# A change to a kernel

A Trainium2 kernel in raw Bass. Each change is traced through the code before it is run; then its result is given, and at the end why.

## The inputs

From the reference program:

~~~python
D_MODEL = 2048
BATCH = 1
SEQ = 256
DEPTH = 1
GRID_W = 64
N_META = 16
EPS = 1e-6
NEG_INF = -1e30
NA_HEADS = 8
NA_HEAD_DIM = 128
NA_WIN_ROWS = 8
NA_WIN_COLS = 16
NA_COL_BLOCK = 16
NA_KEY_COLS = NA_COL_BLOCK + NA_WIN_COLS
MLA_HEADS = 8
MLA_Q_RANK = 512
MLA_KV_RANK = 256
MLA_NOPE_DIM = 128
MLA_ROPE_DIM = 64
MLA_V_DIM = 128
MLA_QK_DIM = MLA_NOPE_DIM + MLA_ROPE_DIM
ROPE_THETA = 10000.0
Q_BLOCK = 128
D_FF = 5632
CONV_W = 3
NA_WIDTH = NA_HEADS * NA_HEAD_DIM
MLA_WIDTH = MLA_HEADS * MLA_V_DIM
D_MIX = NA_WIDTH + MLA_WIDTH
IN_COLS = 3 * NA_WIDTH + MLA_Q_RANK + MLA_KV_RANK + MLA_ROPE_DIM
IN_SPLITS = [NA_WIDTH, 2 * NA_WIDTH, 3 * NA_WIDTH, 3 * NA_WIDTH + MLA_Q_RANK, 3 * NA_WIDTH + MLA_Q_RANK + MLA_KV_RANK]
CONV_WIDTH = 3
CONV_GROUPS = 8
D_CONV = D_MODEL // 2
HGRN_HEADS = 8
HGRN_DK = 128
HGRN_DV = (D_MODEL // 2) // HGRN_HEADS
D_HGRN_K = HGRN_HEADS * HGRN_DK
D_HGRN_V = HGRN_HEADS * HGRN_DV
CHUNK = 64
N_MOD = 6
D_IN = sum(SPLITS)
def setup_inputs(seed=0):
    out = dict(first_inputs(seed))
    for name, value in second_inputs(seed + 1).items():
        if name != "x":
            out[name + "_2"] = value
    return out
def setup_inputs(seed=0):
    import zlib
    import numpy as np
    out = dict(_drawn_inputs(seed))
    spreads = {}
    factors = {'conv_b': 8.0,
     'b_ada_2': 3.462,
     'norm_mix_g_2': 8.0,
     'lb_param_2': 39.951,
     'gnorm_g_2': 200.0,
     'norm_ffn_g_2': 64.0,
     'norm_final_g_2': 21.337}
    for name, (base, spread) in spreads.items():
        noise = np.random.default_rng([zlib.crc32(name.encode()), seed]).standard_normal(out[name].shape)
        drawn = base * np.exp(spread * noise) if base else spread * noise
        out[name] = __import__('jax').numpy.asarray(drawn.astype(out[name].dtype))
    for name, factor in factors.items():
        out[name] = (out[name] * factor).astype(out[name].dtype)
    return out
~~~

## The kernel

This version passes the check below. Parts that the changes do not touch are left out, as marked.

~~~python
from contextlib import ExitStack
import numpy as np
import concourse.bass as bass
from concourse import mybir
F32 = mybir.dt.float32
F32R = mybir.dt.float32r
ALU = mybir.AluOpType
ACT = mybir.ActivationFunctionType
AX = mybir.AxisListType
P = 128
D = 2048
KD = D // P
META = 16
SEQ = 256
# ... lines 15 to 23 left out
SLAB = 2048
ROW_BYTES = 256
LEAD = 3
HID_PLANE = HALF * 256 + 64
# ... lines 28 to 76 left out
NR, NS = 3, 3
# ... lines 78 to 89 left out
        self.operand, self.t0, self.t1, self.tiles, self.banks = operand, t0, t1, tiles, banks
        self.slabs, self.use, self.done = [], [], 0
def make_plan():
    slabs, gemms, order = [], {}, []
    uses = [0] * 4
    parity = [0]
    def add(key, w, k0, nk, c0, ncols, operand, t0, t1, tiles=PAIR, banks=None):
        if banks is None:
            banks = ([0, 1], [2, 3])[parity[0]]
            parity[0] ^= 1
        banks = banks[:len(tiles)]
# ... lines 101 to 109 left out
        g.done = len(slabs)
# ... lines 111 to 116 left out
    for o in ORDER:
        p = int(o[1])
        if o[0] == "m":
            banks = ([0, 1, 2, 3], [2, 3, 0, 1])[parity[0]]
# ... lines 121 to 125 left out
    for n, k0, x in (("outb", 8, XB), ("outa", 0, X0)):
# ... lines 127 to 153 left out
SLABS, GEMMS, GEMM_ORDER = make_plan()
def ticks(nk):
    return {c for c in range(nk) if (c + 1) * 4 % nk == 0 or c == nk - 1}
class Lanes:
# ... lines 158 to 180 left out
    def pump(self, everything=True):
        if everything:
            self.step(self.slow)
        self.step(self.quick)
# ... lines 185 to 199 left out
    for _ in range(n):
        yield
def emit(gen):
    for _ in gen:
# ... lines 204 to 243 left out
def build(nc, A, out):
    ctx = ExitStack()
    with ctx:
# ... lines 247 to 259 left out
        def sem(name):
            return ctx.enter_context(nc.semaphore(name))
        raw = [sb(f"raw{i}", [P, SLAB]) for i in range(NR)]
        wh_off = cursor[0]
        wh = [sb(f"wh{i}", [P, SLAB], F32R) for i in range(NS)]
        assert (cursor[0] - wh_off) % ROW_BYTES == 0
        wl = [sb(f"wl{i}", [P, SLAB], F32R) for i in range(NS)]
        xoff = cursor[0]
        xx = sb("xx", [P, 2, KD, T], F32R)
        xs, _ = at("xs", [P, 2, (KD + 1) * SEQ], F32R, row_home(xoff, wh_off))
        hoff = cursor[0]
        H = sb("H", [P, KD, T])
# ... lines 272 to 280 left out
        rstd = sb("rstd", [P, T])
# ... lines 282 to 287 left out
        ps = [ctx.enter_context(nc.psum_tensor(f"ps{i}", [P, 512], F32)) for i in range(8)]
        PX = ps[4:8]
# ... lines 290 to 315 left out
        out_a, _ = at("out_a", [P, 8, T], F32, hoff)
        out_b, _ = at("out_b", [P, 8, T], F32, hoff + 8 * T * 4)
# ... lines 318 to 320 left out
        raw_in, _ = at("raw_in", [P, 2, KD, T], F32R, limit // 32 * 32 - 8 * KD * T)
        ffn_home = row_home(arena, wh_off)
        raw_ffn = [at(f"raw_ffn{i}", [P, 2, 8, T], F32R, ffn_home + (2 * SEQ + 64 + i * HID_PLANE) * 4)[0] for i in range(2)]
        raw_mix, _ = at("raw_mix", [P, 2, 6, T - Q0], F32R, ffn_home + 2 * HID_PLANE * 4)
# ... lines 325 to 339 left out
        masks32, _ = at("masks32", [P, nmask], F32, oo_home)
# ... lines 341 to 354 left out
        def moving(g, h, k):
            return led(LED[g.operand], h, k) if g.operand in LED else OPERAND[g.operand][:, h, k, g.t0:g.t1]
# ... lines 357 to 401 left out
        def done(key):
            return GEMMS[key].done
# ... lines 404 to 413 left out
        def raw_shift(n, h):
# ... lines 415 to 420 left out
            return [(x, y.unsqueeze(2).to_broadcast([P, k, META - Q0])) for x, y, k in zip(parts, cols, (m, KD - m))]
        def root_of(n):
            return ssq["b"] if n == N_B else rstd
# ... lines 424 to 427 left out
        def shared_free(n, i):
            g = GEMMS[RAW_LAST[n]]
            if i % 8 == 7:
                return s_slab, g.slabs[i // 8] + 1
# ... lines 432 to 435 left out
        def last_use(key, j):
            g = GEMMS[key]
            return s_bank[g.banks[j]], g.use[j]
# ... lines 439 to 443 left out
        s_hi, s_lo, s_slab = sem("slab_hi_split"), sem("slab_lo_split"), sem("slab_multiplied")
        s_part = sem("first_head_multiplied")
        s_bank = [sem(f"bank_read{b}") for b in range(4)]
        s_pa, s_pm, s_pd, s_pp = (sem(f"pair_{n}") for n in ("act_squared", "dve_squared", "added", "summed"))
        s_rs, s_rr = sem("root_taken"), sem("rstd_ready")
# ... lines 449 to 476 left out
        s_bd, s_be = sem("bound_steps"), sem("bound_exps")
        s_gca, s_gcd, s_silu = sem("conv_begun"), sem("conv_left"), sem("gate_activated")
        s_hidh, s_hidl = sem("hidden_hi"), sem("hidden_lo")
        s_mkl, s_mkp = sem("masks_landed"), sem("masks_ready")
        s_sig, s_hf = sem("hgrn_sigmoid"), sem("hgrn_forget")
        s_hpe, s_hact, s_hdve = sem("hgrn_pe"), sem("hgrn_act"), sem("hgrn_dve")
        s_ohh, s_ohl, s_och, s_ocl = (sem(n) for n in ("hgrn_out_hi", "hgrn_out_lo", "conv_out_hi", "conv_out_lo"))
# ... lines 484 to 489 stand in the diff
            return na_sets[head // 2 % 2][j]
        def set_of(p):
            return hsets[p % 2]
        def keys_na(j):
            return T if j < 2 else META
        def key_tiles(nk):
            return [t for t in range(3) if KT[t][0] < nk]
        def sync_program(sp):
            hT = A["hT"].rearrange("(c p) t -> p c t", p=P)
            bias_at = {done(("na", p, 2)) + 2: p for p in range(4)}
            bias_n = [0, 0]
            def load_bias(p):
                rpb, mb = spread, A["na_meta_bias"]
                for j in range(2):
# ... lines 504 to 508 left out
                    for r in range(4):
                        src = bass.AP(tensor=rpb.tensor, offset=rpb.offset + head * GRID * ROW + (3 - r) * 31 + 15,
                                      ap=[[ROW - 1, GRID], [31, 4], [1, GRID]])
                        dst = na_bias[j][64 * (r % 2):64 * (r % 2) + 64, r // 2, META:T].rearrange("p (a b) -> p a b", a=4)
                        sp.dma_start(dst, src).then_inc(s_bias[j], 16)
# ... lines 514 to 517 left out
            for i, (w, kw, _, n, c0, ncols) in enumerate(SLABS):
                if i in bias_at:
                    load_bias(bias_at[i])
                if i == done((1, "down", 1, 7)) + 3:
                    sp.wait_ge(s_slab, done((1, "down", 1, 7)))
                    sp.dma_start(masks32[:, :], A["masks"]).then_inc(s_mkl, 16)
                if i >= NR:
                    sp.wait_ge(s_lo, 2 * (i - NR) + 2)
                view = A[w].rearrange("(c p) n -> p c n", p=P)[:, kw:kw + n, c0:c0 + ncols]
                sp.dma_start(raw[i % NR][:, 0:n * ncols].rearrange("p (c n) -> p c n", c=n), view).then_inc(s_raw[i % NR], 16)
# ... lines 528 to 531 left out
            for q in range(4):
                if q < 3:
                    sp.wait_ge(s_fd, q + 1)
# ... lines 535 to 538 left out
        def tensor_program(pe):
            lanes = Lanes()
            ada_done = [0]
            def gemm_raw(n, key, sums=None):
                g = GEMMS[key]
                t0, t1 = RAW_T0[n], RAW_T1[n]
                if key == ("ckv", 0):
                    t0 = 0
                if key == (1, "up", 0, 0):
                    t0 = 16
                for j, b in enumerate(g.banks):
                    if g.use[j] > 1:
                        pe.wait_ge(s_bank[b], g.use[j] - 1)
                if NORM_SHIFT[n]:
                    pe.wait_ge(s_shl, 2 if n == N_MIX2 else 4)
                for i in g.slabs:
                    _, _, k0, nk, _, ncols = SLABS[i]
                    h = wh[i % NS][:, 0:nk * ncols].rearrange("p (c n) -> p c n", c=nk)
                    l = wl[i % NS][:, 0:nk * ncols].rearrange("p (c n) -> p c n", c=nk)
                    for c in range(nk):
                        k = k0 + c
                        if c == 0:
                            pe.wait_ge(s_lo, 2 * i + 1)
                        if c == nk // 2:
                            pe.wait_ge(s_lo, 2 * i + 2)
# ... lines 564 to 566 left out
                        xh, xl = raw_half(n, 0, k)[:, t0:t1], raw_half(n, 1, k)[:, t0:t1]
                        for j, (o, w) in enumerate(g.tiles):
                            dst = ps[g.banks[j]][0:w, 0:t1 - t0]
                            pe.matmul(dst, h[:, c, o:o + w], xh, start=(k == 0), stop=False)
                            pe.matmul(dst, h[:, c, o:o + w], xl, start=False, stop=False)
                            m = pe.matmul(dst, l[:, c, o:o + w], xh, start=False, stop=(k == KD - 1))
                        if c == nk - 1:
                            m.then_inc(s_slab, 1)
                        elif key == RAW_LAST[n] and k in RAW_SHARED[n]:
                            m.then_inc(s_passed, 1)
                        if c in ticks(nk):
                            lanes.pump(c == nk - 1 or c == nk // 2 - 1)
            def gemm(key, ready=None):
                g = GEMMS[key]
                n = g.t1 - g.t0
                for j, b in enumerate(g.banks):
                    if g.use[j] > 1:
                        pe.wait_ge(s_bank[b], g.use[j] - 1)
                for i in g.slabs:
                    _, _, k0, nk, _, ncols = SLABS[i]
                    last = i == g.slabs[-1]
                    h = wh[i % NS][:, 0:nk * ncols].rearrange("p (c n) -> p c n", c=nk)
                    l = wl[i % NS][:, 0:nk * ncols].rearrange("p (c n) -> p c n", c=nk)
                    for c in range(nk):
                        k = k0 + c
                        if c == 0:
                            pe.wait_ge(s_lo, 2 * i + 1)
                        if c == nk // 2:
                            pe.wait_ge(s_lo, 2 * i + 2)
                        if ready is not None:
                            ready(k)
                        end = last and c == nk - 1
                        for j, (o, w) in enumerate(g.tiles):
                            dst = ps[g.banks[j]][0:w, 0:n]
                            pe.matmul(dst, h[:, c, o:o + w], moving(g, 0, k), start=(k == 0), stop=False)
                            pe.matmul(dst, h[:, c, o:o + w], moving(g, 1, k), start=False, stop=False)
                            m = pe.matmul(dst, l[:, c, o:o + w], moving(g, 0, k), start=False, stop=end)
                            if c == nk - 1 and j == len(g.tiles) - 1:
# ... lines 605 to 610 stand in the diff
                (i,) = g.slabs
                _, _, _, nk, _, ncols = SLABS[i]
                h = wh[i % NS][:, 0:nk * ncols].rearrange("p (c n) -> p c n", c=nk)
                l = wl[i % NS][:, 0:nk * ncols].rearrange("p (c n) -> p c n", c=nk)
                for head in range(2):
                    for j in (2 * head, 2 * head + 1):
                        pe.wait_ge(s_bank[g.banks[j]], g.use[j] - 1)
                    for c in range(nk):
                        if head == 0 and c == 0:
                            pe.wait_ge(s_lo, 2 * i + 1)
                        if head == 0 and c == nk // 2:
                            pe.wait_ge(s_lo, 2 * i + 2)
                        if head == 0 and ready is not None:
                            ready(c)
                        for j in (2 * head, 2 * head + 1):
                            o, w = g.tiles[j]
                            dst = ps[g.banks[j]][0:w, 0:g.t1 - g.t0]
                            pe.matmul(dst, h[:, c, o:o + w], x[:, 0, c, g.t0:g.t1], start=(c == 0), stop=False)
                            pe.matmul(dst, h[:, c, o:o + w], x[:, 1, c, g.t0:g.t1], start=False, stop=False)
                            m = pe.matmul(dst, l[:, c, o:o + w], x[:, 0, c, g.t0:g.t1], start=False, stop=(c == nk - 1))
                        if c == nk - 1:
                            m.then_inc((s_part, s_slab)[head], 1)
                        if head == 1 and c in ticks(nk):
                            lanes.pump(c == nk - 1 or c == nk // 2 - 1)
# ... lines 635 to 641 left out
            def first_sums(n):
                for i in range(KD):
                    pe.wait_ge(s_f2, i + 1)
                    m = pe.matmul(PX[2][:, 0:T], ones, first[i][:, :], start=(i == 0), stop=(i == KD - 1))
                m.then_inc(s_fsum, 1)
            def pair_sums(n):
# ... lines 648 to 650 left out
                if n:
                    pe.wait_ge(s_rs, n)
                for i in range(pairs):
                    pe.wait_ge(s_pd, PAIR_BASE[n] + i + 1)
                    pe.matmul(PX[2][:, 0:m], ones, bufs[i % len(bufs)][0][:, 0:m], start=(i == 0), stop=(i == pairs - 1)).then_inc(s_pp, 1)
            def square_sums(n):
                m = T - (NORM_T0[n] if n < 8 else 16)
                who = "b" if n == N_B else "a"
                count, bufs, bank = SQ_COUNT[n], sq_bufs(n), PX[2]
                pe.wait_ge(s_rs, n)
# ... lines 661 to 674 left out
            def key_rope():
                yield from pause(2)
                pe.wait_ge(s_kr, 1)
                pe.matmul(PX[1][0:64, 0:T], C("rot", 64, 64), kpe[:, :], start=True, stop=True).then_inc(s_krp, 1)
# ... lines 679 to 683 left out
            def ada():
                yield from pause(ADA_LEAD)
                for i in range(24 * 16):
                    g, k = divmod(i, 16)
                    yield
                    if k == 15:
# ... lines 690 to 692 left out
                        for j in range(4):
                            m = pe.transpose(PX[3][:, 128 * j:128 * j + 128], ada_acc[:, 128 * j:128 * j + 128], ident)
# ... lines 695 to 697 left out
            def mod_until(g):
                while ada_done[0] < g:
                    lanes.pump()
            def rstds(lane):
                bank, k2, q2 = PX[lane], lane_r[lane], lane_p[lane]
                pe.matmul(bank[:, 0:T], ones, k2[:, :], start=True, stop=True)
                for j, (t, _) in enumerate(QT):
                    m = pe.matmul(bank[:, 400 + j:401 + j], q2[:, t:t + P], ones[:, 0:1], start=True, stop=True)
                m.then_inc(s_lpe[lane], 1)
            def attend(lane, ACT_EV, DVE_EV, n, v, qk, keys_of):
                bank, pb, ptb, pt2, vt = PX[lane], lane_p[lane], lane_pt[lane], lane_r[lane], lane_vt[lane]
                for j, (o, w) in enumerate(KT):
# ... lines 710 to 713 left out
                def scores(j):
                    o, w = QT[j]
                    for i, (l, r) in enumerate(qk):
# ... lines 717 to 723 left out
                for j, (o, w) in enumerate(QT):
                    nk = keys_of(j)
                    for _ in range(5):
# ... lines 727 to 745 left out
            def mla(j, p):
# ... lines 747 to 759 left out
                pe.matmul(PX[lane][0:64, 0:T - Q0], C("rot", 64), qr[:, Q0:T], start=True, stop=True).then_inc(s_lpe[lane], 1)
# ... lines 761 to 818 left out
            def ffn(b):
                for f in range(2):
                    for g in range(HALF // 2):
# ... lines 822 to 827 left out
                        elif f == 0 and g == 1:
# ... lines 829 to 832 left out
                            else:
                                lanes.resume("ada")
                        else:
                            gemm((b, "gate", f, g))
                            gemm((b, "up", f, g))
                    if b == 2 and f == 0:
                        mod_until(24)
# ... lines 840 to 846 stand in the diff
            def hgrn(p):
                bA, bB = PX[1], PX[2]
                S = set_of(p)
                hq, hi_, hk = S["q"], S["i"], S["k"]
                hA = hi_[:, :, :].rearrange("p a (b c) -> p (a b) c", b=2)
                for j in range(2):
                    pe.wait_ge(*(last_use(("i", p), j) if p else (s_fi, j + 1)))
                if p == 0:
                    pe.wait_ge(s_rs, N_MIX2 + 1)
# ... lines 856 to 940 left out
        def gpsimd_program(pool):
            lanes = Lanes()
            ada_done = [0]
            def gemm(key):
                for i in GEMMS[key].slabs:
                    nk = SLABS[i][3]
                    for c in sorted(ticks(nk)):
                        lanes.pump(c == nk - 1 or c == nk // 2 - 1)
            def norm_lows(n):
                t0 = NORM_T0[n]
                m = T - t0
# ... lines 952 to 1004 left out
            def na(j, p):
                pool.wait_ge(s_bias[j], 96 * (p + 1))
                pool.tensor_tensor(na_bias[j][:, :, META:T], na_bias[j][:, :, META:T],
                                   C("namask", 256).unsqueeze(1).to_broadcast([P, 2, 256]), ALU.add).then_inc(s_nab[j], 1)
                yield from pause(PAUSES[4])
                for _ in range(3):
# ... lines 1011 to 1034 left out
            def mod_until(g):
                while ada_done[0] < g:
                    lanes.pump()
# ... lines 1038 to 1078 left out
            def ffn(b):
                for f in range(2):
# ... lines 1081 to 1093 left out
                    for g in range(8):
                        gemm((b, "down", f, g))
# ... lines 1096 to 1125 left out
            for g in range(8):
                gemm(("wo", g))
                if g == 1:
                    lanes.resume("ada")
                for j in range(2):
                    squares(N_FFN2, 2 * g + j)
                if g == 4:
# ... lines 1133 to 1139 stand in the diff
                pool.tensor_tensor(x, x, rstd[:, 0:SEQ], ALU.mult).then_inc(s_fp, 1)
        def scalar_program(act):
            lanes = Lanes()
            halves = [0]
            def split(upto):
                while halves[0] < min(upto, 2 * len(SLABS)):
                    i, h = divmod(halves[0], 2)
                    nk, ncols = SLABS[i][3], SLABS[i][5]
                    part = slice((0, nk // 2)[h] * ncols, (nk // 2, nk)[h] * ncols)
                    if h == 0:
                        act.wait_ge(s_raw[i % NR], 16 * (i // NR + 1))
                        if i >= NS:
                            act.wait_ge(s_slab, i - NS + 1)
                    act.activation(wh[i % NS][:, part], raw[i % NR][:, part], ACT.Copy).then_inc(s_hi, 1)
                    halves[0] += 1
            def gemm(key):
                for i in GEMMS[key].slabs:
                    nk = SLABS[i][3]
                    split(2 * (i + 2) + 1)
                    for c in range(nk):
                        if c in ticks(nk):
                            lanes.pump(c == nk - 1 or c == nk // 2 - 1)
                        if c == nk // 2 - 1:
                            split(2 * (i + 3))
            def gemm_by_head(key, evict, held=()):
                (i,) = GEMMS[key].slabs
                nk = SLABS[i][3]
# ... lines 1167 to 1171 left out
                for c in range(nk):
                    if c == nk - 1:
                        if not lanes.reached(LAST_SCORES, *held):
                            lanes.pump()
# ... lines 1176 to 1179 left out
                    if c < nk and c in ticks(nk):
                        lanes.pump(c == nk - 1 or c == nk // 2 - 1)
# ... lines 1182 to 1186 left out
            def pair_squares(n):
                bufs = pair_bufs(n)
                m = T - NORM_T0[n]
                for i in range(NORM_CHUNKS[n] // 2):
                    if n == N_CQ and i == 0:
# ... lines 1192 to 1194 left out
                        act.wait_ge(s_slab, done(("ckv", 0)))
# ... lines 1196 to 1208 left out
            def raw_his(n, chunks):
                for i in chunks:
                    act.activation(raw_body(n, 0, i), raw_src(n, i), ACT.Copy, scale=norm_gain(n, i)).then_inc(s_rh, 1)
            def raw_shift_hi(n):
                act.wait_ge(s_mod, 4 if n == N_MIX2 else 16)
                for x, c in raw_shift(n, 0):
                    act.activation(x, c, ACT.Copy).then_inc(s_shh, 1)
            def root(n):
# ... lines 1217 to 1219 left out
                elif n in PAIR_BASE:
# ... lines 1221 to 1225 left out
                act.activation(root_of(n)[:, 0:m], PX[2][:, 0:m], ACT.Sqrt, bias=eps, scale=1.0 / (NORM_D[n] if n < 8 else D)).then_inc(s_rs, 1)
            def norm_his(n, slab_done):
                t0 = NORM_T0[n]
                m = T - t0
                count = NORM_CHUNKS[n]
                if slab_done:
                    act.wait_ge(s_slab, slab_done)
# ... lines 1233 to 1240 left out
                for i in range(count):
# ... lines 1242 to 1248 left out
                    else:
                        act.activation(h, x, ACT.Copy).then_inc(s_nh, 1)
# ... lines 1251 to 1276 left out
            def finish(n, slab_done, *after):
                while lanes.running(*after):
                    yield
                act.wait_ge(s_slab, slab_done)
                for i in range(8):
                    act.activation(norm_dst(n, 0, i), norm_src(n, i), ACT.Copy, scale=norm_gain(n, i)).then_inc(s_ah, 1)
# ... lines 1283 to 1286 left out
            def evac(key, j, w, dst, part=0):
                if part:
                    act.wait_ge(s_part, part)
                else:
                    act.wait_ge(s_slab, done(key))
                s, use = last_use(key, j)
                act.activation(dst, ps[GEMMS[key].banks[j]][0:w, 0:GEMMS[key].t1 - GEMMS[key].t0], ACT.Copy).then_inc(s, 1)
            def attend(lane, PE_EV, DVE_EV, n, dst, keys_of):
# ... lines 1295 to 1301 left out
                act.activation(vt[0:META, 2, :], bank[0:META, 256:384], ACT.Copy).then_inc(s_lact[lane], 1)
                yield from pause(PAUSES[0])
                for j, (o, w) in enumerate(QT):
# ... lines 1305 to 1320 left out
                    act.activation(pt2[0:META, o - Q0:o - Q0 + w], bank[0:META, 256:256 + w], ACT.Copy).then_inc(s_lact[lane], 1)
                    yield from pause(PAUSES[3])
                    yield MORE
                    if j == 2:
                        act.wait_ge(s_lpe[lane], event(PE_EV, "pv", n))
                        act.activation(dst, bank[:, 0:T - Q0], ACT.Copy).then_inc(s_lact[lane], 1)
# ... lines 1327 to 1334 left out
            def mla(j, p):
                lane, n, head = 2 + j, p, 2 * p + j
                sqa, sqb = lane_p[lane], lane_pt[lane][0:64, :, :].rearrange("p a b -> p (a b)")[:, 0:T]
                for dst, src, key, b in ((sqa[:, Q0:T], mla_q[j][:, Q0:T], "qup", 2 * j), (sqb[:, Q0:T], mla_qr[j][0:64, Q0:T], "qup", 2 * j + 1),
                                         (lane_r[lane][:, :], mla_k[j][:, :], "kvup", 2 * j)):
                    act.wait_ge(*last_use((key, p), b))
                    act.activation(dst, src, ACT.Square).then_inc(s_lact[lane], 1)
# ... lines 1342 to 1439 left out
            def final_gain(c):
                x = H[:, c, 16:T]
                act.wait_ge(s_sq["a"], SQ_ACT[8] + c + 1)
                act.activation(x, x, ACT.Copy, scale=V("fin_g", c)).then_inc(s_fa, 1)
            def ffn(b):
                gc_use = 2 * HALF * (b - 1)
                for f in range(2):
                    for g in range(HALF // 2):
# ... lines 1448 to 1459 left out
                        act.wait_ge(s_slab, done(gate))
                        for j in range(2):
# ... lines 1462 to 1474 left out
                            else:
                                s, _ = last_use(gate, j)
# ... lines 1477 to 1481 left out
                        for j in range(2):
                            u = first_use + j
                            act.wait_ge(*last_use(up, j))
                            if f == 1 and g == 0 and j == 0:
                                act.wait_ge(s_slab, done((b, "down", 0, 7)))
                            act.activation(led(hid, 0, 2 * g + j), gct[u % NGC][:, :], ACT.Copy).then_inc(s_hidh, 1)
                    for g in range(8):
                        gemm((b, "down", f, g))
                        for j in range(2):
                            if f == 1:
                                c = 2 * g + j
                                squares(N_MIX2 if b == 1 else 8, c, H[:, c, 16:T], *last_use((b, "down", 1, g), j))
# ... lines 1494 to 1503 left out
            lanes.start("norm", norm_his(N_FFN1, done(("outa", 7))), front=True)
            ffn(1)
            lanes.start("norm", norm_his(N_MIX2, 0), front=True)
            def hgrn(p):
                bA, bB = PX[1], PX[2]
                flat = lambda x: x[:, :, :].rearrange("p a b -> p (a b)")
                act.wait_ge(s_hpe, event(H_PE, "tr", p))
                act.activation(hvt[:, :, :], bA[:, :].rearrange("p (a b) -> p a b", a=4), ACT.Copy).then_inc(s_hact, 1)
# ... lines 1512 to 1516 left out
                act.activation(hB[:, :, :], bA[:, 0:256].rearrange("p (a b) -> p a b", a=2), ACT.Copy).then_inc(s_hact, 1)
# ... lines 1518 to 1520 left out
                act.activation(flat(hQ), bB[:, :], ACT.Copy).then_inc(s_hact, 1)
# ... lines 1522 to 1526 left out
                for n in range(2):
                    act.wait_ge(s_hdve, event(H_DVE, "mu", p))
                    act.activation(oo[:, 0, 2 * p + n, :], hQ[:, n, :], ACT.Copy).then_inc(s_ohh, 1)
                yield
            for p in range(4):
                for n in "qfig":
                    key = (n, p)
                    gemm(key)
                    act.wait_ge(s_slab, done(key))
                    if p >= 2 and n == "q":
                        act.wait_ge(s_ohl, 2 * (p - 2) + 2)
                    for j in range(2):
                        src, dst = ps[GEMMS[key].banks[j]][:, 0:SEQ], set_of(p)[n][:, j, :]
                        s, _ = last_use(key, j)
                        if p == 0 and n == "q":
                            act.wait_ge(*last_use(key, j))
                            act.activation(dst, ssq["ab"[j]][:, 0:SEQ], ACT.Sigmoid, bias=shift_of(j)).then_inc(s_sig, 1)
                        elif n == "i" and p:
                            act.activation(dst, src, ACT.Copy).then_inc(s, 1)
                        elif n == "i":
                            act.wait_ge(*last_use(key, j))
                            act.activation(dst, ssq["ab"[j]][:, 0:SEQ], ACT.Identity, bias=shift_of(4 + j)).then_inc(s_fi, 1)
                        elif p == 0 and n == "f":
                            act.wait_ge(*last_use(key, j))
                            act.activation(dst, ssq["ab"[j]][:, 0:SEQ], ACT.Sigmoid, bias=shift_of(2 + j)).then_inc(s_fs, 1)
                        elif n == "f":
                            act.activation(dst, src, ACT.Sigmoid).then_inc(s, 1)
                        else:
                            act.activation(dst, src, ACT.Sigmoid).then_inc(s_sig, 1)
                lanes.drain("hgrn")
                lanes.start("hgrn", hgrn(p), slow=True)
            for p in range(4):
                gemm(("ac", p))
                act.wait_ge(s_slab, done(("ac", p)))
                if p:
                    act.wait_ge(s_ocl, 2 * p)
                for j in range(2):
                    s, _ = last_use(("ac", p), j)
                    act.activation(cu[:, j, :], ps[GEMMS[("ac", p)].banks[j]][:, 0:SEQ], ACT.Copy).then_inc(s, 1)
                gemm(("ax", p))
                for j in range(2):
                    act.wait_ge(*last_use(("ax", p), j))
                    act.activation(cy[:, j, :], cu[:, j, :], ACT.Copy, scale=V("vw2", 2 * p + j)).then_inc(s_cy, 1)
# ... lines 1570 to 1572 left out
                for j in range(2):
                    act.wait_ge(*last_use(("ab", p), j))
                    act.activation(conv[:, 0, 2 * p + j, :], cy[:, j, :], ACT.Copy).then_inc(s_och, 1)
            lanes.drain("hgrn")
            sgbuf = [(cu, cy), (cu2, cy2)]
            def merged_split():
                for c in range(12):
                    yield
                    act.wait_ge(s_mg, c + 1)
                    act.activation(led(xs, 0, c), merged[:, c, :], ACT.Copy).then_inc(s_mgh, 1)
            for gs in [(g,) for g in range(6)] + [(6, 7)]:
                for g in gs:
                    if g >= 2:
                        act.wait_ge(s_mg, 2 * (g - 2) + 2)
                    for n, buf in zip(("ga", "gb"), sgbuf[g % 2]):
                        key = (n, g)
                        gemm(key)
                        act.wait_ge(s_slab, done(key))
                        if g == 0:
                            act.wait_ge(s_ocl, 8)
                        for j in range(2):
                            s, _ = last_use(key, j)
                            act.activation(buf[:, j, :], ps[GEMMS[key].banks[j]][:, 0:SEQ], ACT.Sigmoid).then_inc(s, 1)
                if len(gs) == 2:
                    act.wait_ge(s_slab, done(("gb", 7)))
# ... lines 1598 to 1602 left out
            for c in range(12, KD):
                act.wait_ge(s_mg, c + 1)
                act.activation(led(xs, 0, c), merged[:, c, :], ACT.Copy).then_inc(s_mgh, 1)
# ... lines 1606 to 1610 left out
                    act.wait_ge(s_gain, 4)
                    raw_shift_hi(N_FFN2)
                raw_his(N_FFN2, RAW_LAG[N_FFN2].get(g, []))
                if g == 0:
                    ready_sqrt()
            lanes.start("norm", norm_his(N_FFN2, done(("wo", 7))), front=True)
            ffn(2)
# ... lines 1618 to 1623 stand in the diff
            ada_done = [0]
            def split(upto):
                while halves[0] < min(upto, 2 * len(SLABS)):
                    i, h = divmod(halves[0], 2)
                    nk, ncols = SLABS[i][3], SLABS[i][5]
                    part = slice((0, nk // 2)[h] * ncols, (nk // 2, nk)[h] * ncols)
                    dve.wait_ge(s_hi, halves[0] + 1)
                    dve.tensor_tensor(wl[i % NS][:, part], raw[i % NR][:, part], wh[i % NS][:, part].bitcast(F32), ALU.subtract).then_inc(s_lo, 1)
                    halves[0] += 1
            def gemm(key):
                for i in GEMMS[key].slabs:
                    nk = SLABS[i][3]
                    split(2 * (i + 2) + 1)
                    for c in range(nk):
                        if c in ticks(nk):
                            lanes.pump(c == nk - 1 or c == nk // 2 - 1)
                        if c == nk // 2 - 1:
                            split(2 * (i + 3))
# ... lines 1642 to 1670 left out
            def raw_shift_lo(n):
                dve.wait_ge(s_shh, 2 if n == N_MIX2 else 4)
                for (x, c), (h, _) in zip(raw_shift(n, 1), raw_shift(n, 0)):
                    dve.tensor_tensor(x, c, h.bitcast(F32), ALU.subtract).then_inc(s_shl, 1)
            def unscaled(key, j, width, dst, src0=0):
                s, _ = last_use(key, j)
                dve.tensor_tensor(dst, ps[GEMMS[key].banks[j]][:, src0:src0 + width], rstd[:, 0:width], ALU.mult).then_inc(s, 1)
            def keep_shift(key, j, to):
                dve.tensor_copy(shift_of(to), ps[GEMMS[key].banks[j]][:, 0:1]).then_inc(s_sv, 1)
            def reciprocal(n):
                m = T - (NORM_T0[n] if n < 8 else 16)
                dve.wait_ge(s_rs, n + 1)
                x = root_of(n)[:, 0:m]
                dve.reciprocal(x, x).then_inc(s_rr, 1)
            def query_out(g):
                dve.wait_ge(s_slab, done(("cq", g)))
                dve.wait_ge(s_rr, 1)
                for j in range(2):
                    s, _ = last_use(("cq", g), j)
                    dve.tensor_tensor(cq[:, 2 * g + j, Q0:T], ps[GEMMS[("cq", g)].banks[j]][:, 0:T - Q0], rstd[:, Q0:T], ALU.mult).then_inc(s, 1)
            def norm_scales(n):
                t0 = NORM_T0[n]
                m = T - t0
# ... lines 1694 to 1702 left out
                if n in RAW_NORMS:
                    yield from pause(ROOT_AT[n])
                    reciprocal(n)
# ... lines 1706 to 1708 left out
                dve.wait_ge(s_rr, n + 1)
# ... lines 1710 to 1712 left out
                for i in range(count):
# ... lines 1714 to 1718 left out
                    elif old >= 0:
                        dve.wait_ge(s_nlv, NORM_HALF[n] + old // 2 + 1)
                    x = nx_bufs(n)[i % len(nx_bufs(n))][:, 0:m]
                    dve.scalar_tensor_tensor(out=x, in0=norm_src(n, i), scalar=norm_gain(n, i), in1=rstd[:, 0:m], op0=ALU.mult, op1=ALU.mult).then_inc(s_nx, 1)
# ... lines 1723 to 1729 left out
            def latent():
                pair_squares(N_CQ)
                yield from pause(3)
                reciprocal(N_CQ)
# ... lines 1734 to 1737 left out
                reciprocal(N_CKV)
# ... lines 1739 to 1753 left out
            def scaled_out(key, j, n, i):
                s, _ = last_use(key, j)
# ... lines 1756 to 1758 left out
                dve.tensor_tensor(x, ps[GEMMS[key].banks[j]][:, 0:T - Q0], root_of(n)[:, 0:T - Q0], ALU.mult).then_inc(s, 1)
                dve.wait_ge(*last_use(key, j))
                return x
            def key_rope():
# ... lines 1763 to 1766 left out
                dve.tensor_tensor(lane_r[1][0:64, 0:T], PX[1][0:64, 0:T], sin, ALU.mult).then_inc(s_kr, 1)
# ... lines 1768 to 1770 left out
            def attend(lane, PE_EV, ACT_EV, DVE_EV, n, bias, keys_of):
# ... lines 1772 to 1775 left out
                for j, (o, w) in enumerate(QT):
# ... lines 1777 to 1793 left out
                    dve.reciprocal(cc[0:w, 2:3], cc[0:w, 1:2]).then_inc(s_ldve[lane], 1)
# ... lines 1795 to 1802 left out
            def rstds(lane, ACT_EV, n):
# ... lines 1804 to 1807 left out
                dve.reciprocal(r[:, :], r[:, :]).then_inc(s_ldve[lane], 1)
                dve.wait_ge(s_lact[lane], event(ACT_EV, "sq", n))
                dve.reciprocal(rq, rq).then_inc(s_ldve[lane], 1)
                yield MORE
            def mla(j, p):
# ... lines 1813 to 1824 left out
                dve.tensor_tensor(sqa[0:64, Q0:T], PX[lane][0:64, 0:T - Q0], sin[:, Q0:T], ALU.mult).then_inc(s_ldve[lane], 1)
# ... lines 1826 to 1843 left out
            def ada():
                yield from pause(ADA_LEAD)
                for i in range(24 * 16):
# ... lines 1847 to 1857 left out
                    if k == 15:
# ... lines 1859 to 1861 left out
                        dve.tensor_reduce(x, PX[3][:, :].rearrange("p (a b) -> p a b", a=4), AX.X, ALU.add).then_inc(s_asum, 1)
# ... lines 1863 to 1869 left out
            def gain_of(k, name, groups):
                dst = one_sc[:, 16 * k:16 * k + 16]
                dve.wait_ge(s_mod, groups)
                dve.tensor_scalar(dst, mod[:, 16 + 48 * k:32 + 48 * k], 1.0, None, ALU.add).then_inc(s_gain, 1)
                dve.wait_ge(s_gain, gains[0] + 1)
                dve.tensor_tensor(dst, dst, V(name, 0, 16), ALU.mult).then_inc(s_gain, 1)
                gains[0] += 2
            def residual(key, j, c, t0, scale=None, old=None):
                s, use = last_use(key, j)
                new = ps[GEMMS[key].banks[j]][:, 0:T - t0]
                dst = H[:, c, t0:T]
                old = dst if old is None else old
                if scale is None:
                    dve.tensor_tensor(dst, new, old, ALU.add).then_inc(s, 1)
                else:
                    dve.scalar_tensor_tensor(out=dst, in0=new, scalar=scale, in1=old, op0=ALU.mult, op1=ALU.add).then_inc(s, 1)
# ... lines 1886 to 1897 left out
            dve.wait_ge(s_slab, done(("ckv", 0)))
# ... lines 1899 to 1939 left out
            def bounds():
# ... lines 1941 to 1947 left out
                dve.reciprocal(lbs, lbs).then_inc(s_bd, 1)
# ... lines 1949 to 1952 left out
            for g in range(8):
# ... lines 1954 to 1956 left out
                dve.wait_ge(s_slab, done(("outb", g)))
                dve.wait_ge(s_rr, N_B + 1)
# ... lines 1959 to 1967 left out
            for g in range(8):
                gemm(("outa", g))
                if g == 0:
# ... lines 1971 to 1973 left out
                    dve.wait_ge(s_rr, N_A + 1)
                dve.wait_ge(s_slab, done(("outa", g)))
# ... lines 1976 to 1982 left out
            def ffn(b):
                gc_use = 2 * HALF * (b - 1)
                for f in range(2):
                    for g in range(HALF // 2):
# ... lines 1987 to 1992 left out
                        if f == 0 and g < 2:
                            dve.wait_ge(s_slab, done(gate))
                            dve.wait_ge(s_rr, (N_FFN1 if b == 1 else N_FFN2) + 1)
# ... lines 1996 to 2004 left out
                        if b == 1:
                            for j in range(2):
                                u = first_use + j
                                n = HALF * f + 2 * g + j
                                gc, src = gct[u % NGC], ps[j]
                                s, _ = last_use(gate, j)
# ... lines 2011 to 2022 left out
                        dve.wait_ge(s_slab, done(up))
                        for j in range(2):
                            u = first_use + j
                            gc = gct[u % NGC]
                            s, _ = last_use(up, j)
                            if b == 1:
                                dve.wait_ge(s_silu, u + 1)
                            elif f == 0 and g < 2:
# ... lines 2031 to 2033 left out
                            if f == 0 and g == 0 and b == 1:
                                dve.tensor_tensor(gc[:, :], gc[:, :], rstd[:, 16 - Q0:T - Q0], ALU.mult).then_inc(s_gs, 1)
                                dve.wait_ge(s_gs, j + 1)
                            if f == 0 and g == 0 and b == 2:
                                x = ssq["ab"[j]][:, 0:SEQ]
                                keep_shift(up, j, 2 + j)
                                dve.tensor_tensor(x, ps[2 + j][:, META - Q0:T - Q0], rstd[:, 0:SEQ], ALU.mult).then_inc(s_gs, 1)
                                dve.wait_ge(s_gs, 2 + j + 1)
                                dve.wait_ge(s_sv, 8 + j + 1)
                                dve.scalar_tensor_tensor(out=gc[:, :], in0=x, scalar=shift_of(2 + j), in1=gc[:, :], op0=ALU.add, op1=ALU.mult).then_inc(s, 1)
                            else:
                                dve.tensor_tensor(gc[:, :], ps[2 + j][:, 0:256], gc[:, :], ALU.mult).then_inc(s, 1)
                            dve.wait_ge(s_hidh, u + 1)
                            dve.tensor_tensor(led(hid, 1, 2 * g + j), gc[:, :], led(hid, 0, 2 * g + j).bitcast(F32), ALU.subtract).then_inc(s_hidl, 1)
                    if b == 2 and f == 0:
# ... lines 2049 to 2061 stand in the diff
                            gain_of(0, "mix2_g", 8)
                            dve.wait_ge(s_gain, 2)
                        if b == 1 and f == 1:
                            if g == 1:
                                raw_shift_lo(N_MIX2)
                            raw_lows(N_MIX2, RAW_LAG[N_MIX2].get(g, []))
            lanes.start("norm", norm_scales(N_FFN1), front=True)
# ... lines 2069 to 2071 left out
            def hgrn(p):
                bA, bB = PX[1], PX[2]
# ... lines 2074 to 2080 left out
                def grow(lv):
# ... lines 2082 to 2086 left out
                    dve.tensor_tensor(Rv[:, :, 0, :], Rv[:, :, 0, :], Pv[:, :, 1, m - 1:m].to_broadcast([P, nb, m]), ALU.mult).then_inc(s_hdve, 1)
                    dve.wait_ge(s_hdve, at_event(f"gr{lv}"))
                    dve.tensor_tensor(Pv[:, :, 1, :], Pv[:, :, 1, :], Pv[:, :, 0, m - 1:m].to_broadcast([P, nb, m]), ALU.mult).then_inc(s_hdve, 1)
# ... lines 2090 to 2095 left out
                for lv in range(8):
# ... lines 2097 to 2113 left out
                    mk = lmask(lv).unsqueeze(1).to_broadcast([P, 4, P])
# ... lines 2115 to 2127 left out
                dve.reciprocal(flat(hR), flat(hR)).then_inc(s_hdve, 1)
# ... lines 2129 to 2143 left out
            for p in range(4):
                for n in "qfig":
                    key = (n, p)
                    gemm(key)
                    if p == 0 and n == "q":
                        dve.wait_ge(s_slab, done(key))
                        dve.wait_ge(s_rr, N_MIX2 + 1)
# ... lines 2151 to 2153 left out
                    if p == 0 and n == "f":
                        dve.wait_ge(s_slab, done(key))
# ... lines 2156 to 2159 left out
                    if p == 0 and n == "i":
                        dve.wait_ge(s_slab, done(key))
# ... lines 2162 to 2165 left out
                    for j in range(2):
                        d, src, c = set_of(p)[n][:, j, :], ps[GEMMS[key].banks[j]][:, 0:SEQ], 2 * p + j
                        s, use = last_use(key, j)
                        if n == "f":
                            dve.wait_ge(*((s, use) if p else (s_fs, j + 1)))
                            dve.tensor_scalar(d, d, oml[:, c:c + 1], lb[:, c:c + 1], ALU.mult, ALU.add).then_inc(s_hf, 1)
                        elif n == "q" and p == 0:
# ... lines 2173 to 2175 left out
                        elif n != "i":
# ... lines 2177 to 2181 left out
            for p in range(4):
                gemm(("ac", p))
                gemm(("ax", p))
                for j in range(2):
                    c = 2 * p + j
                    u, y = cu[:, j, :], cy[:, j, :]
                    s, _ = last_use(("ax", p), j)
                    dve.wait_ge(s_slab, done(("ax", p)))
                    dve.wait_ge(*last_use(("ac", p), j))
                    dve.tensor_tensor(u, ps[GEMMS[("ax", p)].banks[j]][:, 0:SEQ], u, ALU.mult).then_inc(s, 1)
# ... lines 2192 to 2196 left out
                dve.wait_ge(s_slab, done(("ab", p)))
                for j in range(2):
                    c = 2 * p + j
                    y = cy[:, j, :]
                    s, _ = last_use(("ab", p), j)
                    dve.wait_ge(s_cv, 2 * c + 2)
                    dve.tensor_tensor(y, ps[GEMMS[("ab", p)].banks[j]][:, 0:SEQ], y, ALU.mult).then_inc(s, 1)
# ... lines 2204 to 2215 left out
            for gs in [(g,) for g in range(6)] + [(6, 7)]:
# ... lines 2217 to 2222 left out
                for g in gs:
                    ga, gb = sgbuf[g % 2]
                    gemm(("ya", g))
                    dve.wait_ge(s_slab, done(("ya", g)))
                    for j in range(2):
                        c = 2 * g + j
                        s, _ = last_use(("ya", g), j)
                        dve.wait_ge(*last_use(("ga", g), j))
                        dve.tensor_tensor(merged[:, c, :], ps[GEMMS[("ya", g)].banks[j]][:, 0:SEQ], ga[:, j, :], ALU.mult).then_inc(s, 1)
                    gemm(("yb", g))
                    dve.wait_ge(s_slab, done(("yb", g)))
                    for j in range(2):
                        c = 2 * g + j
                        s, use = last_use(("yb", g), j)
                        dve.wait_ge(*last_use(("gb", g), j))
                        dve.tensor_tensor(gb[:, j, :], ps[GEMMS[("yb", g)].banks[j]][:, 0:SEQ], gb[:, j, :], ALU.mult).then_inc(s, 1)
                        dve.wait_ge(s, use)
# ... lines 2240 to 2244 left out
            for g in range(8):
# ... lines 2246 to 2248 left out
                dve.wait_ge(s_slab, done(("wo", g)))
# ... lines 2250 to 2252 left out
                    residual(("wo", g), j, c, 16, mod[:, 32 + c:33 + c])
                if g == 4:
                    mod_until(20)
                    gain_of(1, "ffn2_g", 20)
                    dve.wait_ge(s_gain, 4)
                if g == 5:
                    raw_shift_lo(N_FFN2)
# ... lines 2260 to 2271 stand in the diff
        scalar_program(nc.scalar)
        vector_program(nc.vector)
_WEIGHTS = ["w_in", "w_q_up", "w_kv_up", "w_out", "w_gate", "w_up", "w_down", "w_ada_2", "w_in_2", "w_conv_out_2",
            "w_hgrn_out_2", "w_o_2", "w_ffn_gate_2", "w_ffn_up_2", "w_ffn_down_2", "na_rpb", "na_meta_bias"]
def lay_out(inputs):
    a = {n: np.ascontiguousarray(inputs[n][0]) for n in _WEIGHTS}
    a["hT"] = np.ascontiguousarray(np.concatenate([inputs["meta_tokens"], inputs["x"][0]], 0).T)
# ... lines 2279 to 2288 left out
    flat = np.concatenate([np.asarray(rows[n]) for n, _ in VEC_ROWS])
# ... lines 2290 to 2308 left out
~~~

## The check

Each version is built for the chip and then run in the instruction-level simulator with its race detector on. The run must end, and the outputs must be finite and agree with the reference within bounds. A version can fail by a data race, a semaphore race, a deadlock, NaN or inf, wrong values, a read of memory that it has not written, or a refusal by the build. The simulator fills memory that was never written with NaN and refuses most reads of bytes that still belong to an earlier tile.

## Change 1, to the kernel above

~~~diff
--- before.py
+++ after.py
@@ -484,6 +484,7 @@
         s_cy, s_cv = sem("taps_begun"), sem("taps_added")
         s_mg, s_mgh, s_mgl = sem("merged_ready"), sem("merged_hi"), sem("merged_lo")
         s_fp, s_fa, s_fd, s_out = sem("final_pool"), sem("final_act"), sem("final_dve"), sem("out_written")
+        s_tile, s_fr = sem("last_product_first_tile"), sem("final_root_copied")
         ROW = 7 * 31
         spread = nc.dram_tensor("spread", [HEADS, GRID * ROW], F32).ap()
         def sets_of(head, j):
@@ -605,6 +606,31 @@
                                 m.then_inc(s_slab, 1)
                         if c in ticks(nk):
                             lanes.pump(c == nk - 1 or c == nk // 2 - 1)
+            def gemm_by_tile(key):
+                g = GEMMS[key]
+                for j, (o, w) in enumerate(g.tiles):
+                    pe.wait_ge(s_bank[g.banks[j]], g.use[j] - 1)
+                    for i in g.slabs:
+                        _, _, k0, nk, _, ncols = SLABS[i]
+                        h = wh[i % NS][:, 0:nk * ncols].rearrange("p (c n) -> p c n", c=nk)
+                        l = wl[i % NS][:, 0:nk * ncols].rearrange("p (c n) -> p c n", c=nk)
+                        for c in range(nk):
+                            k = k0 + c
+                            if j == 0 and c == 0:
+                                pe.wait_ge(s_lo, 2 * i + 1)
+                            if j == 0 and c == nk // 2:
+                                pe.wait_ge(s_lo, 2 * i + 2)
+                            end = i == g.slabs[-1] and c == nk - 1
+                            dst = ps[g.banks[j]][0:w, 0:g.t1 - g.t0]
+                            pe.matmul(dst, h[:, c, o:o + w], moving(g, 0, k), start=(k == 0), stop=False)
+                            pe.matmul(dst, h[:, c, o:o + w], moving(g, 1, k), start=False, stop=False)
+                            m = pe.matmul(dst, l[:, c, o:o + w], moving(g, 0, k), start=False, stop=end)
+                            if j == 1 and c == nk - 1:
+                                m.then_inc(s_slab, 1)
+                            elif end:
+                                m.then_inc(s_tile, 1)
+                            if j == 1 and c in ticks(nk):
+                                lanes.pump(c == nk - 1 or c == nk // 2 - 1)
             def gemm_by_head(key, ready=None):
                 g = GEMMS[key]
                 x = OPERAND[g.operand]
@@ -840,7 +866,10 @@
                     def hidden(k):
                         pe.wait_ge(s_hidl, 2 * HALF * (b - 1) + HALF * f + k + 1)
                     for g in range(8):
-                        gemm((b, "down", f, g), hidden if g == 0 else None)
+                        if (b, f, g) == (2, 1, 7):
+                            gemm_by_tile((b, "down", f, g))
+                        else:
+                            gemm((b, "down", f, g), hidden if g == 0 else None)
                         if b == 1 and f == 1 and g == 0:
                             mod_until(8)
             ffn(1)
@@ -1133,7 +1162,7 @@
                     mod_until(20)
             lanes.start("norm", norm_lows(N_FFN2), front=True)
             ffn(2)
-            pool.wait_ge(s_rr, 9)
+            pool.wait_ge(s_fr, 1)
             for c in range(12, KD):
                 x = H[:, c, 16:T]
                 pool.wait_ge(s_fa, c + 1)
@@ -1618,6 +1647,8 @@
             final_gain(14)
             root(8)
             final_gain(15)
+            act.wait_ge(s_rr, 9)
+            act.activation(rstd[:, 0:SEQ], PX[0][:, 0:SEQ], ACT.Copy).then_inc(s_fr, 1)
         def vector_program(dve):
             lanes = Lanes()
             halves = [0]
@@ -2049,13 +2080,16 @@
                         mod_until(24)
                     for g in range(8):
                         gemm((b, "down", f, g))
-                        dve.wait_ge(s_slab, done((b, "down", f, g)))
+                        if (b, f, g) != (2, 1, 7):
+                            dve.wait_ge(s_slab, done((b, "down", f, g)))
                         if b == 2:
                             dve.wait_ge(s_mod, 24)
                         for j in range(2):
                             c = 2 * g + j
                             if f == 1:
                                 dve.wait_ge(*last_use((b, "down", 0, g), j))
+                            if (b, f, g) == (2, 1, 7):
+                                dve.wait_ge(*((s_slab, done((b, "down", f, g))) if j else (s_tile, 1)))
                             residual((b, "down", f, g), j, c, 16, mod[:, 80 + c:81 + c] if b == 2 else None)
                         if b == 1 and f == 1 and g == 0:
                             mod_until(8)
@@ -2260,12 +2294,13 @@
                 raw_lows(N_FFN2, RAW_LAG[N_FFN2].get(g, []))
             lanes.start("norm", norm_scales(N_FFN2), front=True)
             ffn(2)
-            reciprocal(8)
+            dve.wait_ge(s_rs, 9)
+            dve.reciprocal(PX[0][:, 0:SEQ], rstd[:, 0:SEQ]).then_inc(s_rr, 1)
             dve.wait_ge(s_rr, 9)
             for q in range(3):
                 x = H[:, 4 * q:4 * q + 4, 16:T]
                 dve.wait_ge(s_fa, 4 * q + 4)
-                dve.tensor_tensor(x, x, rstd[:, 0:SEQ].unsqueeze(1).to_broadcast([P, 4, SEQ]), ALU.mult).then_inc(s_fd, 1)
+                dve.tensor_tensor(x, x, PX[0][:, 0:SEQ].unsqueeze(1).to_broadcast([P, 4, SEQ]), ALU.mult).then_inc(s_fd, 1)
         sync_program(nc.sync)
         tensor_program(nc.tensor)
         gpsimd_program(nc.gpsimd)
~~~

### Trace

1. The hunks in order.
 - Semaphores `s_tile` and `s_fr` are added.
 - PE gains `gemm_by_tile`: tile outer, slab inner, touching `wh`/`wl`, two product banks, `s_bank`, `s_lo`, `s_slab`, `s_tile`.
 - PE `ffn` uses it for `(2, 1, 7)` only.
 - Pool waits `s_fr >= 1` in place of `s_rr >= 9`, then reads `rstd`.
 - ACT, after `final_gain(15)`, waits `s_rr >= 9` and copies `PX[0][:, 0:SEQ]` into `rstd`.
 - DVE moves the last product's wait into the `j` loop: `s_tile` for j = 0, `s_slab` for j = 1.
 - DVE's last reciprocal goes from `rstd` to `PX[0]`, and the three final multiplies read `PX[0]`.

2. Slab residency in `gemm_by_tile`. Can tile 0 run through all slabs before any is released? D_FF = 5632 gives 44 chunks, and two halves of 22. At 256 columns, SLAB = 2048 holds 8 chunks, so 22 chunks need three slabs, such as 8, 8, 6. The split lines of `make_plan` are left out, but `g.slabs[i // 8]` elsewhere agrees with eight chunks a slab. Call the slabs a, a+1, a+2; with NS = 3 they take three different slots. ACT's split of a+2 waits `s_slab >= i - NS + 1` = a, meaning slabs 0..a-1 are multiplied, which precedes this product. This is the last product, so `min(upto, 2 * len(SLABS))` stops ACT from asking for a slot again. The raw loads need `s_lo >= 2*(i - NR) + 2`, which for a+2 is the split of a-1. No cycle arises.

3. Semaphore counts there. At j = 0, only `end` (last chunk of slab a+2) increments, through `elif end`, so `s_tile` becomes 1. At j = 1, each slab's last chunk increments `s_slab` once, three in all, as the plain `gemm` did. On tile 1 no `s_lo` wait is made, but PE passed both halves of every slab during tile 0. Each tile has its own bank and its own `start=(k == 0)`, so neither clears the other's has_written bits. The bank waits `g.use[j] - 1` match the earlier conditional ones. `hidden` was passed only at g = 0, so its absence at g = 7 drops nothing.

4. Lanes on PE. Could a pump now wait for something behind it in PE's own stream? Pumps occur only at j = 1, with the same ticks. A lane step that needs the square of chunk 14 depends on DVE's residual of tile 0, which needs `s_tile`; that increment was issued before any j = 1 matmul. A step that needs chunk 15 could only be reached at the end, and `m.then_inc(s_slab, 1)` stands before `lanes.pump(...)`. That keeps it live.

5. DVE's residual. For c = 14 it waits `last_use((2,"down",0,7),0)` and `s_tile >= 1`, then reads the first bank while PE may write the second. These are different banks, so the Trainium skill's collision rule for one bank × quadrant does not bite. For c = 15 it waits `s_slab` for the whole product. `old` is H, written by DVE's own residual of f = 0, whose bank semaphore is waited for. The ACT squares wait for the same `last_use` increments as before.

6. The final scale, first trip. `root(8)` writes `rstd` and raises `s_rs` to 9. DVE waits `s_rs, 9` and writes `PX[0][:, 0:256]`, 1024 bytes in one 2 KiB bank, fp32. A VectorE write of a 4-byte dtype into PSUM is legal. The multiply takes H from SBUF and only one input from PSUM, which is also legal. The width agrees: T - 16 = 256 = SEQ.

7. Earlier owners of `PX[0]`. The printed user is attention lane 0 in the first block. DVE has since waited on many `s_hi` and `s_slab` values raised by ACT and PE after that work, so the old accesses are ordered. The bank is written in full over the columns then read.

8. `rstd` reuse. Does ACT's copy overwrite `rstd` while DVE still reads it? DVE's reciprocal raises `s_rr` to 9 on completion, and ACT waits for 9. DVE's multiplies no longer name `rstd`. Pool reads it only after `s_fr >= 1`, raised by the copy. Chunks 12 to 15 are guarded by `s_fa >= c + 1`. Write-after-read and read-after-write on `rstd` are closed.

9. `PX[0]` after `s_rr` reaches 9. Two engines wait for that same value:
 - ACT: `act.wait_ge(s_rr, 9)`, then `act.activation(rstd[:, 0:SEQ], PX[0][:, 0:SEQ], ACT.Copy)`.
 - DVE: `dve.wait_ge(s_rr, 9)`, then at q = 0 `dve.wait_ge(s_fa, 4)`, then the multiply reading `PX[0][:, 0:SEQ]` over 128 partitions.

 Does `s_fa` order them? At q = 0 it asks for 4, at q = 1 for 8, at q = 2 for 12. All of these gains precede `root(8)` if the printed tail `final_gain(14)`, `root(8)`, `final_gain(15)` follows chunk order; in any case every gain is issued before ACT's copy, so no value of `s_fa` can stand for the copy. DVE has no wait on `s_fr`. ACT has no wait on `s_fd`. Hence the ACT read and all three DVE reads are unordered.

10. Is read beside read harmless? As bytes, yes. As a bank, no: the Trainium skill's PSUM page says ScalarE-read with VectorE-read on one bank × quadrant raises `PSUM_COLLISION`, and colliding readers mostly get wrong data. Both reads cover all four quadrants of one bank. The DVE multiply walks 4 × 256 = 1024 elements per partition, about 1.1 µs at one element per cycle, and three follow; ACT's copy of 256 elements starts from the same `s_rr` release or after `final_gain(15)`. Overlap is the ordinary schedule.

11. Other places. The first three outputs wait on `s_fd`, still incremented once per q. Space does not change. Two more semaphores are added; the total cannot be formed from the printed lines.

12. Weighing. The PE split, the residual order and the `rstd` handover hold. What remains is the unordered ScalarE and VectorE access to the bank of `PX[0]`. It involves only reads, so a detector that looks solely at bytes would let it by; taken as a bank conflict it is met at the first final multiply. The forecast is a PSUM bank conflict.

Verdict before the run: it fails with a data race (chance of passing: 37 in 100).

### Result

The version failed with a data race.

~~~text
PsumBankConflict: PSUM bank conflict (core 0): DVE READ(ps4) and the earlier Activation READ(ps4) both use PSUM bank 4, partitions 0-31, and nothing orders them: the earlier instruction is Activation instruction #1865 and engine DVE is only synchronized with Activation instructions through #1863.
Prior Instruction I-29718 : ACT Activation wait:S[rstd_ready]>=9 out=[dt.float32@rstd_70_set:[[272, 128], [1, 256]]] in=[dt.float32@ps4_set:[[512, 128], [1, 256]], 0, 1, 0] func=ActivationFunctionType.Copy  update:S[final_root_copied]++1
Current Instruction I-35444 : DVE TensorTensor wait:S[final_act]>=4 out=[dt.float32@H_60_set+16:[[4352, 128], [272, 4], [1, 256]]] in=[dt.float32@H_60_set+16:[[4352, 128], [272, 4], [1, 256]], dt.float32@ps4_set:[[512, 128], [0, 4], [1, 256]]] op=AluOpType.mult  update:S[final_dve]++1
~~~

## Trying a fix

Step 9 found it: ACT's copy #1865 into `rstd` and DVE's multiply at `s_fa >= 4` both read `ps4`, while DVE knows ACT only through #1863. The repair must order all three multiplies after that copy; `s_fr`, which the copy raises, supplies this with one wait.

~~~diff
--- before.py
+++ after.py
@@ -2298,4 +2298,5 @@
             dve.reciprocal(PX[0][:, 0:SEQ], rstd[:, 0:SEQ]).then_inc(s_rr, 1)
             dve.wait_ge(s_rr, 9)
+            dve.wait_ge(s_fr, 1)
             for q in range(3):
                 x = H[:, 4 * q:4 * q + 4, 16:T]
~~~

The copy completes before `s_fr` reaches 1, so each DVE read of `PX[0]` follows ACT's read of that bank. No cycle arises: the copy needs `s_rr` at 9, raised by the earlier reciprocal, and gains that need only residual results. Pool's wait on the same count is unaffected. No space or count changes. The remaining risk is a fault in the tail that this conflict hid, which looks small. Chance of passing: 93 in 100.

The patched version passed the check.

The run confirms that waiting for the copy clears the conflict, with nothing behind it; the patched version was not run on a chip. The patch cures the fault and keeps the whole change. It gives up the first multiply's overlap with the copy and with `final_gain(15)` ahead of it. Holding ACT's copy until `s_fd` is 3 would also order the reads, so the try's "must order all three multiplies after that copy" is too strong. The forecast's "need only residual results" is inexact: `final_gain` waits on `s_sq["a"]`. The lines that raise it are left out, so for those gains the absence of a cycle rests on the run.

## Why change 1 failed

The Trainium skill's PSUM page gives the rule: two engines' accesses to one bank and quadrant must be ordered, reads against reads included. Before the change the reciprocal stayed in `rstd` in SBUF, so DVE and Pool could read it together and no bank was involved.

A chip would be harmed when the two reads overlap: the page measured ScalarE-read with VectorE-read raising the collision error on 20 of 20 executes, with readers mostly getting wrong data. This kernel on a chip: not run.

The trace in hindsight. Steps 9 and 10 decided it. Recounted, the multiply covers 4 × 256 = 1024 elements, about 1.07 µs at 0.96 GHz, so "about 1.1 µs" holds. Step 10's "three follow" is a miscount: `for q in range(3)` makes three multiplies in all, so two follow the first, and the forecast does not rest on it.

Step 2's "8, 8, 6" and step 3's "three in all" rest on left-out lines of `make_plan`. Step 4's claim that a step needing chunk 15 "could only be reached at the end" rests on left-out lane code. Step 7 infers the ordering with earlier users of `PX[0]` from unprinted attention code.

The result settles step 12's doubt: the checker does compare banks between readers. The patched version keeps `gemm_by_tile` and `s_tile`, so steps 2 to 5 met no objection in the simulator.

To carry over. When an operand is placed in PSUM, list every engine that reads or writes its bank, and check that semaphores order each pair of accesses by different engines to the same bank and quadrant, reads against reads included. Two engines released by the same semaphore value are not ordered with each other by that value.
